# A change to a kernel

A Trainium2 kernel in Tile. Each change is traced through the code before it is run; then its result is given, and at the end why.

## The inputs

From the reference program:

~~~python
D_MODEL = 1024
BATCH = 1
SEQ = 1024
DEPTH = 1
DEC_BATCH = 8
DEC_SEQ = 8
PAST_LEN = 512
PAGE_SIZE = 128
N_BRANCH = 4
MIX_W = D_MODEL // 4
SB_HEADS = 4
SB_HD = MIX_W // SB_HEADS
SB_BLOCK = 128
SB_BIAS_INIT = -7.0
CONV_W = 3
RW_HD = 64
RW_HEADS = MIX_W // RW_HD
RW_DECAY_LORA = 32
RW_A_LORA = 32
RW_G_LORA = 64
RW_COLS = 3 * MIX_W + RW_DECAY_LORA + RW_A_LORA + RW_G_LORA
RW_GN_EPS = 64e-5
CHUNK = 128
SGU_GROUPS = 4
SGU_GD = MIX_W // SGU_GROUPS
N_MEM = 256
X_HEADS = 4
X_HD = D_MODEL // X_HEADS
D_FF = 4 * D_MODEL
ALPHA = (2 * DEPTH) ** 0.25
BETA = (8 * DEPTH) ** -0.25
LN_EPS = 1e-5
OFF_B = 3 * MIX_W
OFF_C = 6 * MIX_W
OFF_D = OFF_C + RW_COLS
IN_COLS = OFF_D + 2 * MIX_W
kernel_name = 'stickbreak_conv_rwkv7_sgu_hybrid_step'
~~~

The reference program's inputs, by name, type and shape:

~~~text
x_prompt: float32 [1, 1024, 1024]
x_sample: float32 [8, 8, 1024]
mem_prompt: float32 [1, 256, 1024]
cache_k: float32 [1, 40, 128, 4, 64]
cache_v: float32 [1, 40, 128, 4, 64]
page_table: int32 [8, 4]
cache_mem_k: float32 [1, 8, 256, 4, 256]
cache_mem_v: float32 [1, 8, 256, 4, 256]
state_conv: float32 [1, 8, 2, 256]
state_wkv: float32 [1, 8, 4, 64, 64]
state_shift: float32 [1, 8, 896]
w_in: float32 [1, 1024, 2944]
sb_bias: float32 [1, 4]
w_gate: float32 [1, 1024, 4096]
b_gate: float32 [1, 4096]
w_branch: float32 [1, 4, 256, 1024]
w_o: float32 [1, 1024, 1024]
conv_w: float32 [1, 3, 256]
rw_mu: float32 [1, 896]
rw_w0: float32 [1, 256]
rw_w2: float32 [1, 32, 256]
rw_a0: float32 [1, 256]
rw_a2: float32 [1, 32, 256]
rw_g2: float32 [1, 64, 256]
rw_kk: float32 [1, 256]
rw_ka: float32 [1, 256]
rw_rk: float32 [1, 4, 64]
rw_gn_g: float32 [1, 256]
rw_gn_b: float32 [1, 256]
sgu_ln_g: float32 [1, 256]
sgu_ln_b: float32 [1, 256]
sgu_ws: float32 [1, 4, 128, 128]
sgu_b: float32 [1, 4, 128]
w_mq: float32 [1, 1024, 1024]
w_mk: float32 [1, 1024, 1024]
w_mv: float32 [1, 1024, 1024]
w_mo: float32 [1, 1024, 1024]
w_up: float32 [1, 1024, 4096]
w_down: float32 [1, 4096, 1024]
ln1_g: float32 [1, 1024]
ln1_b: float32 [1, 1024]
ln2_g: float32 [1, 1024]
ln2_b: float32 [1, 1024]
ln3_g: float32 [1, 1024]
ln3_b: float32 [1, 1024]
~~~

## The kernel

This version passes the check below. Parts that the changes do not touch are left out, as marked.

~~~python
from contextlib import ExitStack
import numpy as np
import concourse.bass as bass
import concourse.tile as tile
from concourse import mybir
F32 = mybir.dt.float32
F32R = mybir.dt.float32r
I32 = mybir.dt.int32
AF = mybir.ActivationFunctionType
ALU = mybir.AluOpType
AX = mybir.AxisListType
PSUM = bass.MemoryType.PSUM
DRAM = bass.MemoryType.DRAM
T = 1088
NP = 1024
CH = ((0, 384), (384, 384), (768, 320))
DEC = float(np.exp(-0.5))
ALPHA = float(2.0 ** 0.25)
C_BG, C_CONV, C_MU, C_W0, C_A0, C_KK, C_KA, C_RK, C_GNG, C_GNB, C_SB = 0, 32, 38, 45, 47, 49, 51, 53, 55, 57, 59
NVEC = 63
CTEMPS = 7
ABUFS = 4
EARLY, LATE = (1, 3), (2, 0)
HR = (slice(0, 64), slice(64, 128))
def sv(a, x):
    return a.rearrange("p (s x) -> p s x", x=x)
class Kern:
    def __init__(self, ctx, tc, I, O, dbg=None):
        self.ctx, self.tc, self.nc, self.I, self.O, self.dbg = ctx, tc, tc.nc, I, O, dbg
        self.wk2 = False
    def pool(self, name, bufs=1, **kw):
        if kw.get("space") is not DRAM:
            kw["reuse_waits"] = "tile"
        return self.tc.tile_pool(name=name, bufs=bufs, **kw)
    def g(self, name, shape=None, pool=None, dtype=F32):
        return (pool or self.gp).tile(shape or [128, 1152], dtype, name=name, tag="g")
    def mm_ps(self, name="mm"):
        self.mmi += 1
        return self.mmp[self.mmi % len(self.mmp)].tile([128, 512], F32, name=name, tag="mm")
    def wk_ps(self, name="wk", tag="wk"):
        return self.psw.tile([128, 512], F32, name=name, tag=tag, bufs=2 if tag == "wk" and self.wk2 else None)
    def act_tables(self, *after):
        ld = self.nc.scalar.preload_act_table_set("natural_log_exp_and_others")
        for a in after:
            self.tc.add_manual_dep(ld.ins, a.ins.name, mybir.DependencyInfo(mybir.DependencyClass.NoSync, mybir.DependencyReason.DATA),
                                   reason="the functions before it are in another set")
    def split_w(self, src, eng=None, pool=None):
# ... lines 48 to 53 left out
        raw = self.wraw.tile([128, 1024], F32, name="wraw", tag="raw")
        nc.sync.dma_start(raw, src)
        hi = ph.tile([128, 1024], F32R, name="whi", tag="hi")
        lo = pl.tile([128, 1024], F32R, name="wlo", tag="lo")
        nc.scalar.copy(hi, raw)
        (eng or self.lo_eng).tensor_sub(lo, raw, hi.bitcast(F32))
        return hi, lo
    def gemm_b(self, ps, n, w, x, kts=8, first=True, last=True):
        nc = self.nc
        steps = []
        for kt in range(kts):
            (wh, wl), (xh, xl) = w(kt), x(kt)
            steps += [(wh, xh), (wh, xl), (wl, xh)]
        for i, (a, b) in enumerate(steps):
            nc.tensor.matmul(ps[:, :n], a, b, start=first and i == 0, stop=last and i == len(steps) - 1)
    def gemm_a(self, ps, n, t, act, w, kts=8):
        nc = self.nc
        steps = []
        for kt in range(kts):
            ah, al = act(kt, t)
            wh, wl = w(kt)
            steps += [(ah, wh), (ah, wl)] if t == 8 else [(ah, wh), (al, wh), (ah, wl)]
        for i, (a, b) in enumerate(steps):
            nc.tensor.matmul(ps[:, :n], a, b, start=i == 0, stop=i == len(steps) - 1)
    @staticmethod
    def chunk_act(hi, lo):
        def f(kt, t):
            c, o = (2, 256) if t == 8 else (t // 3, (t % 3) * 128)
            return hi[c][:, kt, o:o + 128], (None if t == 8 else lo[c][:, kt, o:o + 128])
        return f
    def split_act(self, ps, hi, lo, c, kt, off, n):
        nc = self.nc
        nc.scalar.copy(hi[c][:, kt, off:off + n], ps)
        nc.vector.tensor_sub(lo[c][:, kt, off:off + n], ps, hi[c][:, kt, off:off + n].bitcast(F32))
        e = off + n
        if c == 2 and e == 320:
            nc.vector.tensor_copy(hi[2][:, kt, 320:384], lo[2][:, kt, 256:320].bitcast(F32))
    def run(self):
        tc, nc, I, O = self.tc, self.nc, self.I, self.O
# ... lines 93 to 100 left out
        ident = self.ident = const.tile([128, 128], F32, name="ident")
        vec = self.vec = const.tile([128, NVEC], F32, name="vec")
        eps = self.eps = const.tile([128, 4], F32, name="eps")
# ... lines 104 to 111 left out
        self.hC = self.dr.tile([128, 7, 1097], F32, name="hC")
        self.hD = self.dr.tile([128, 9, 512], F32, name="hD")
        self.qk = self.dr.tile([4, 128, T], F32, name="qk")
        self.vA = self.dr.tile([2, 128, 1152], F32, name="vA")
        self.br = [self.dr.tile([2, 128, T], F32, name=f"br{i}") for i in range(4)]
        self.early = {i: self.dr.tile([8, 128, T], F32, name=f"gate{i}") for i in EARLY}
        self.mkv = self.dr.tile([2, 128, 2048], F32, name="mkv")
        self.bonus = self.dr.tile([128, 2, T], F32, name="bonus")
        self.x1d = self.dr.tile([9, 128, 1024], F32, name="x1d")
# ... lines 121 to 124 left out
        cc = s_c.enter_context(self.pool("cC", side="right"))
        self.psw = s_c.enter_context(self.pool("psc", 1, space=PSUM))
# ... lines 127 to 141 left out
        self.psw = s_a.enter_context(self.pool("psA", 1, space=PSUM))
# ... lines 143 to 164 left out
        self.psw = s_m.enter_context(self.pool("psg", 3, space=PSUM))
# ... lines 166 to 169 left out
        self.psw = ctx.enter_context(self.pool("psw2", 4, space=PSUM))
        self.rest(act, w)
    def load_x(self, c):
        nc, I = self.nc, self.I
        n = CH[c][1]
        for k in range(8):
            rv = self.ct("xraw").rearrange("p r n -> p (r n)")[:, :n]
            nc.sync.dma_start(rv, I[f"x{c}"][:, k, :])
            nc.scalar.copy(self.xhi[c][:, k, :n], rv)
            nc.vector.tensor_sub(self.xlo[c][:, k, :n], rv, self.xhi[c][:, k, :n].bitcast(F32))
        if c == 2:
            nc.vector.tensor_copy(self.xhi[2][:, :, 320:384], self.xlo[2][:, :, 256:320].bitcast(F32))
    def h_tile(self, src, chunks=(0, 1, 2), w=None):
        hi, lo = w or self.split_w(src)
        for c in chunks:
            c0, n = CH[c]
            ps = self.mm_ps()
            self.gemm_b(ps, n, lambda kt: (hi[:, kt * 128:kt * 128 + 128], lo[:, kt * 128:kt * 128 + 128]),
                        lambda kt: (self.xhi[c][:, kt, :n], self.xlo[c][:, kt, :n]))
            yield c, c0, n, ps
    def h_a(self):
        nc, I, O = self.nc, self.I, self.O
# ... lines 192 to 215 left out
        for pr in range(2):
            nc.gpsimd.dma_start(self.vA[pr], st[pr].rearrange("p a b -> p (a b)"))
            nc.gpsimd.dma_start(O["v"][pr], st[pr].rearrange("p a b -> p (a b)"))
    def sb_chunk(self, ps, w, bias, carry, mask):
        nc = self.nc
        z, e = (self.ab.tile([128, 512], F32, name=x, tag=x) for x in ("z", "e"))
# ... lines 222 to 232 left out
        nc.vector.tensor_tensor_scan(rev, rev, rev, carry if carry is not None else 0.0, op0=ALU.add, op1=ALU.max)
# ... lines 234 to 236 left out
    def transpose_sb(self, blocks):
        nc = self.nc
        dst = self.ab.tile([128, 4, 128], F32, name="wT", tag="wT")
        nb, rows = len(blocks), blocks[0].shape[-1]
        ps = self.psw.tile([128, 512], F32, name="wtp", tag="wtp", bufs=1)
        for j, b in enumerate(blocks):
            nc.tensor.transpose(ps[:rows, j * 128:j * 128 + 128], b, self.ident)
        nc.vector.tensor_copy(dst[:rows, :nb, :], ps[:rows, :nb * 128].rearrange("p (j q) -> p j q", q=128))
        return dst
    def branch_a(self, ca):
        nc, I = self.nc, self.I
        am = ca.tile([128, 518], F32, name="am")
        nc.sync.dma_start(am, I["amask"])
        pt = ca.tile([128, 40], I32, name="pt")
        nc.sync.dma_start(pt, I["page_table"])
        ptf = ca.tile([128, 40], F32, name="ptf")
# ... lines 253 to 255 left out
        rows = ca.tile([128, 40], I32, name="rows")
        nc.vector.tensor_copy(rows, ptf)
        own = []
        for pr in range(2):
            qs = ca.tile([128, 64], F32, name="qs", tag="qs", bufs=2)
            nc.sync.dma_start(qs, self.qk[pr][:, NP:T])
            qb = ca.tile([128, 4, 4, 16], F32, name=f"qb{pr}")
# ... lines 263 to 266 left out
            kv = ca.tile([128, 192], F32, name=f"kv{pr}")
            nc.sync.dma_start(kv[:, 0:64], self.qk[2 + pr][:, NP:T])
            nc.sync.dma_start(kv[0:64, 64:192], self.vA[pr][0:64, NP:1152])
            qc = ca.tile([128, 8, 16], F32, name=f"qc{pr}")
# ... lines 271 to 273 left out
        bias = ca.tile([128, 1], F32, name="sbb")
# ... lines 275 to 277 left out
        wP = ca.tile([128, 4, 8, 2, 16], F32, name="wP")
        for pr in range(2):
# ... lines 280 to 282 left out
            kT, v = self.gp.tile([128, NP], F32, name="kT", tag="kT"), self.gp.tile([128, 8, 128], F32, name="v", tag="v")
            nc.sync.dma_start(kT, self.qk[2 + pr][:, 0:NP])
            nc.sync.dma_start(v.rearrange("p a b -> p (a b)"), self.vA[pr][:, 0:NP])
            for i4 in range(2):
                qT = self.gp.tile([128, 512], F32, name="qT", tag="qT")
                nc.sync.dma_start(qT, self.qk[pr][:, i4 * 512:i4 * 512 + 512])
                yo = self.ab.tile([128, 4, 128], F32, name="yo", tag="yo", bufs=1)
                for i in range(4 * i4, 4 * i4 + 4):
# ... lines 291 to 293 left out
                    for o in range(i // 4 * 512, -1, -512):
                        w = min(512, n - o)
                        zps = [self.psw.tile([128, 512], F32, name="z", tag="z", bufs=1) for _ in range(2)]
                        for hh in range(2):
                            nc.tensor.matmul(zps[hh][:, :w], qT[HR[hh], i % 4 * 128:i % 4 * 128 + 128], kT[HR[hh], o:o + w], start=True, stop=True)
                        for hh in range(2):
# ... lines 300 to 302 left out
                            wT = self.ab.tile([128, 4, 128], F32, name="wT", tag="wT")
# ... lines 304 to 309 left out
                yT = self.ab.tile([128, 512], F32, name="wT", tag="wT")
                nc.vector.tensor_copy(yT, self.transpose_sb([yo[:, j, :] for j in range(4)]))
                nc.gpsimd.dma_start(self.br[0][pr, :, i4 * 512:i4 * 512 + 512], yT)
    def transpose_sb(self, blocks):
        ps = self.psw.tile([128, 512], F32, name="wtp", tag="wtp", bufs=1)
        for j, b in enumerate(blocks):
            self.nc.tensor.transpose(ps[:b.shape[-1], j * 128:j * 128 + 128], b, self.ident)
        return ps
    def gather(self, t, src, rows, j):
        self.nc.gpsimd.indirect_dma_start(t, None, src, bass.IndirectOffsetOnAxis(ap=rows[:, j:j + 1], axis=0))
    def sample_a(self, s4, own, bias, am, rows, wP):
        nc, I = self.nc, self.I
        zp = self.psw.tile([128, 512], F32, name="zp", tag="d", bufs=1)
        q32 = lambda pr, s: own[pr][0][:, 2 * s4 + s // 2, 2 * (s % 2):2 * (s % 2) + 2, :].rearrange("p a b -> p (a b)")
        for p in range(2):
            for j in range(4):
                for s in (2 * p, 2 * p + 1):
                    kp = self.ab.tile([128, 256], F32, name="kp", tag="kp", bufs=3)
# ... lines 328 to 333 left out
        for pr in range(2):
            nc.tensor.matmul(zo[64 * pr:64 * pr + 64, 0:64], own[pr][2][:, 64 * s4:64 * s4 + 64], own[pr][1][:, 0:64], start=True, stop=True)
        m0 = 256 + 128 * s4
        wo, S = self.sb_chunk(zo[:, 0:64], 64, bias, None, (0, 64, am[:, m0:m0 + 64], am[:, m0 + 64:m0 + 128]))
# ... lines 338 to 340 left out
        dst = wP.rearrange("p u a s r -> p (u a) s r").rearrange("p (c t) s r -> p c (t s) r", t=2)
        for par in range(2):
            nc.vector.tensor_copy(dst[:, :, 3 * par, :], src[:, :, par, :])
        wTo = self.ab.tile([64, 128], F32, name="wTo", tag="yos", bufs=2)
        nc.vector.tensor_copy(wTo, self.transpose_sb([wo[:, 0:64]])[0:64, 0:128])
        y = self.psw.tile([128, 512], F32, name="ysp", tag="d", bufs=1)
        for pr in range(2):
            nc.tensor.matmul(y[64 * pr:64 * pr + 64, 0:128], wTo[:, 64 * pr:64 * pr + 64], own[pr][1][0:64, 64:192], start=True, stop=False)
        for s in range(4):
            vp = self.ab.tile([128, 4, 256], F32, name="vp", tag="vp", bufs=1)
# ... lines 351 to 356 left out
        ys = self.ab.tile([128, 128], F32, name="ys", tag="yos", bufs=2)
        nc.vector.tensor_copy(ys, y[:, 0:128])
        ps = self.transpose_sb([ys])
        yo = self.ab.tile([128, 64], F32, name="yos", tag="yos", bufs=2)
        for hh in range(2):
            nc.vector.tensor_copy(sv(yo[HR[hh]], 8), ps[HR[hh], 0:128].rearrange("p (s h q) -> p s h q", h=2, q=8)[:, :, hh, :])
        nc.gpsimd.dma_start(self.br[0][:, :, NP + 32 * s4:NP + 32 * s4 + 32].rearrange("r p n -> p r n"), yo.rearrange("p (r n) -> p r n", r=2))
    def branch_b(self):
        nc, I, O, db = self.nc, self.I, self.O, self.db
        for pr in range(2):
# ... lines 367 to 370 left out
            stc = self.sm.tile([128, 16], F32, name="stc", tag="stc")
# ... lines 372 to 382 left out
            cv = self.sm.tile([128, 9, 2], F32, name="cv", tag="cv")
# ... lines 384 to 398 left out
    def h_d(self):
        nc, I = self.nc, self.I
        for half in range(2):
            w = [self.split_w(I["w_d"][half * 2 + j]) for j in range(2)]
            wd = lambda kt: tuple(a[:, (kt % 4) * 256:(kt % 4) * 256 + 256] for a in w[kt // 4])
            for t0 in (0, 4, 8):
# ... lines 405 to 415 left out
                P = 128 if t0 < 8 else 64
                nc.gpsimd.dma_start(self.hD[:P, t0:t0 + nt, half * 256:half * 256 + 256], st[:P, :nt])
    def branch_d(self, dp):
        nc, I, O = self.nc, self.I, self.O
        gb = dp.tile([128, 2, 256], F32, name="sgln")
        nc.sync.dma_start(gb.rearrange("p a b -> p (a b)"), I["sgu_ln"])
        sb = dp.tile([128, 8], F32, name="sgub")
        nc.sync.dma_start(sb, I["sgu_b"])
        ws = dp.tile([128, 4, 128], F32, name="ws")
        nc.sync.dma_start(ws.rearrange("p a b -> p (a b)"), I["sgu_ws"])
        w8 = dp.tile([64, 4, 64], F32, name="ws8")
        nc.sync.dma_start(w8.rearrange("p a b -> p (a b)"), I["sgu_ws8"])
        tm = dp.tile([128, 192], F32, name="tmask")
# ... lines 429 to 431 left out
        for t0, nt in ((0, 4), (4, 4), (8, 1)):
            P, w, b0 = (128, ws, 0) if t0 < 8 else (64, w8, 4)
            u, v = (dp.tile([128, 4, 256], F32, name=x, tag=x) for x in ("du", "dv"))
# ... lines 435 to 443 left out
            for g in range(4):
                e = slice(64 * g, 64 * g + 64)
                ps = self.psw.tile([128, 512], F32, name="dg", tag="d", bufs=1)
# ... lines 447 to 449 left out
            for pr in range(2):
                ps = self.psw.tile([128, 512], F32, name="dtr", tag="d", bufs=1)
# ... lines 452 to 454 left out
                yT = dp.tile([128, 512], F32, name="yTD", tag="yTD")
                nc.scalar.copy(yT[:, :n], ps[:, :n])
                nc.gpsimd.dma_start(self.br[3][pr, :, t0 * 128:t0 * 128 + n], yT[:, :n])
    def layer_norm(self, d, P, n, g, b):
        nc = self.nc
        ng = (n + 511) // 512
        st = self.sm.tile([128, 2, 6], F32, name="bn", tag="bn")
        for i in range(ng):
            nc.vector.bn_stats(st[:P, i, :], d[:, i * 512:min(n, i * 512 + 512)])
        mv = self.sm.tile([128, 2], F32, name="mv", tag="bnmv")
        nc.vector.bn_aggr(mv[:P], st[:P, :ng, :])
        rs = self.sm.tile([128, 3], F32, name="rs", tag="bnrs")
# ... lines 467 to 472 left out
    def ct(self, name, tag="t"):
        return self.tp.tile([128, 2, 264], F32, name=name, tag=tag, bufs=CTEMPS if tag == "t" else 4)
    def cf(self, name, n, tag="t"):
        return self.ct(name, tag).rearrange("p r n -> p (r n)")[:, :2 * n].rearrange("p (r n) -> p r n", n=n)
    def h_c(self, cc):
        nc, I, O = self.nc, self.I, self.O
        sh0 = cc.tile([128, 56], F32, name="sh0")
        shn = cc.tile([128, 7, 9], F32, name="shn")
        nc.sync.dma_start(sh0, I["shift0"])
        st, w = {}, {}
        def head(m):
            st[m] = t = self.g("stC", pool=self.db)
            nc.vector.memset(t[:, 0:1], 0.0)
            nc.vector.tensor_copy(sv(t[:, 1025:1097], 9)[:, :, 0:1], sh0[:, 8 * m:8 * m + 8].rearrange("p (s x) -> p s x", x=1))
        def part(m, chunks):
            smp = sv(st[m][:, 1025:1097], 9)
            for c, c0, n, ps in self.h_tile(None, chunks, w[m]):
                k = min(n, NP - c0)
                nc.scalar.copy(st[m][:, 1 + c0:1 + c0 + k], ps[:, :k])
                if k < n:
                    nc.scalar.copy(smp[:, :, 1:9], sv(ps[:, k:n], 8))
        def tail(m):
            nc.vector.tensor_copy(shn[:, m, 0:1], st[m][:, 1024:1025])
            nc.vector.tensor_copy(shn[:, m, 1:9].rearrange("p (s x) -> p s x", x=1), sv(st[m][:, 1025:1097], 9)[:, :, 8:9])
            nc.gpsimd.dma_start(self.hC[:, m], st[m][:, :1097])
# ... lines 498 to 513 left out
    def branch_c(self, cc):
        nc, I, O = self.nc, self.I, self.O
        vec = self.vec
        self.cc = cc
        cm = self.cm = cc.tile([128, 648], F32, name="cmask")
        self.lw = cc.tile([128, 256], F32, name="lw")
        self.smask = cc.tile([128, 320], F32, name="smask")
        self.omu = cc.tile([128, 7], F32, name="omu")
# ... lines 522 to 525 left out
        self.S = [cc.tile([128, 2, 2, 64], F32, name=f"S{i}") for i in range(2)]
# ... lines 527 to 529 left out
        TT = self.TT = cc.tile([128, 8, 128], F32, name="TT")
# ... lines 531 to 548 left out
        for hh in range(2):
            nc.gpsimd.dma_start(O["p_wkv"][HR[hh]], self.S[0][HR[hh], :, hh, :])
    def c_pre(self, c):
        nc, vec, cc = self.nc, self.vec, self.cc
        smp = c == 4
        n, x, o, w = (64, 8, 1025, 72) if smp else (256, 64, 256 * c, 257)
        ns = n // x
        V = lambda q, pr: vec[:, q + pr:q + pr + 1]
# ... lines 557 to 559 left out
        def shifted(m, k, name, tag="t"):
            raw, xs = self.ct("raw"), self.cf(name, n, tag)
            nc.sync.dma_start(raw[:, :k, :w], self.hC[:, m:m + k, o:o + w])
            for i in range(k):
                mu, om = vec[:, C_MU + m + i:C_MU + m + i + 1], self.omu[:, m + i:m + i + 1]
                if smp:
                    cur, prev, out = sv(raw[:, i, 0:72], 9)[:, :, 1:9], sv(raw[:, i, 0:72], 9)[:, :, 0:8], sv(xs[:, i], 8)
                else:
                    cur, prev, out = raw[:, i, 1:n + 1], raw[:, i, 0:n], xs[:, i]
                nc.scalar.mul(out, prev, mu)
                nc.vector.scalar_tensor_tensor(out, cur, om, out, op0=ALU.mult, op1=ALU.add)
            return xs
        def headsum(a):
            ps = self.wk_ps("hs")
            nc.tensor.matmul(ps[:, :2 * n].rearrange("p (r n) -> p r n", n=n), self.bones, a, start=True, stop=True)
            return ps[:, :2 * n].rearrange("p (r n) -> p r n", n=n)
        xl = shifted(6, 1, "xl")[:, 0]
        tl = d["tl"] = cc.tile([128, 256], F32, name="tl", tag="tl", bufs=3)
# ... lines 578 to 581 left out
        for rows, dst, b in ((slice(0, 32), sg, C_W0), (slice(32, 64), a, C_A0)):
# ... lines 583 to 589 left out
        for pr in range(2):
            nc.vector.tensor_tensor_scan(sg[:, pr], self.smask[:, 256:320] if smp else self.smask[:, 0:256], sg[:, pr], 0.0, op0=ALU.mult, op1=ALU.add)
        Pp = flat(self.ct("Pp"))[:, :2 * ns * (x + 1)].rearrange("p (s x) -> p s x", x=x + 1)
        pc = d["pc"] = cc.tile([128, 2, 8], F32, name="pc", tag="pc", bufs=2)
# ... lines 594 to 598 left out
        else:
# ... lines 600 to 605 left out
            nc.gpsimd.tensor_copy(pc[:, :, 4:5], m4[:, :, 0:1])
        nc.scalar.activation(pc[:, :, 0:8 if smp else 5], pc[:, :, 0:8 if smp else 5], AF.Exp, scale=-DEC)
        nc.scalar.activation(sx, Pp[:, :, 1:x + 1], AF.Exp, scale=DEC)
        nc.scalar.activation(Pp, Pp, AF.Exp, scale=-DEC)
        Pi = sg
        kk, rn = self.cf("kkv", n), self.cf("rn", n)
        for pr in range(2):
            nc.scalar.mul(kk[:, pr], k[:, pr], V(C_KK, pr))
        nc.scalar.activation(rn, kk, AF.Square)
        ps = headsum(rn)
        nc.vector.tensor_scalar(rn, ps, 1e-24, None, op0=ALU.max)
        self.rsqrt(rn, self.cf("rs", n), kk, nc.gpsimd)
        at, bh, kh, v = (self.cf(q, n, "v") for q in ("at", "bh", "kh", "v"))
        rt = flat(cc.tile([128, 2, 256], F32, name="rt", tag="rt", bufs=2))[:, :2 * n].rearrange("p (r n) -> p r n", n=n)
        nc.vector.scalar_tensor_tensor(by(at), by(kk), -1.0, Pp[:, :, 0:x], op0=ALU.mult, op1=ALU.mult)
        nc.gpsimd.tensor_mul(bh, kk, a)
        nc.vector.tensor_mul(bh, bh, Pi)
        for pr in range(2):
            nc.vector.tensor_scalar(a[:, pr], a[:, pr], 1.0, V(C_KA, pr), op0=ALU.subtract, op1=ALU.mult)
        nc.vector.scalar_tensor_tensor(k, a, 1.0, k, op0=ALU.add, op1=ALU.mult)
        nc.gpsimd.tensor_mul(kh, k, Pi)
        r = shifted(0, 2, "xr")
        nc.vector.tensor_mul(by(rt), by(r), Pp[:, :, 1:x + 1])
        for pr in range(2):
            nc.vector.scalar_tensor_tensor(r[:, pr], r[:, pr], V(C_RK, pr), k[:, pr], op0=ALU.mult, op1=ALU.mult)
        raw = self.ct("raw")
        nc.sync.dma_start(raw[:, :, :w], self.hC[:, 4:6, o:o + w])
        for i in range(2):
            mu, om = vec[:, C_MU + 4 + i:C_MU + 5 + i], self.omu[:, 4 + i:5 + i]
            if smp:
                cur, prev, out = sv(raw[:, i, 0:72], 9)[:, :, 1:9], sv(raw[:, i, 0:72], 9)[:, :, 0:8], sv(v[:, i], 8)
            else:
# ... lines 638 to 641 left out
        nc.vector.tensor_mul(r, ps, v)
        c0 = NP if smp else 256 * c
        nc.gpsimd.dma_start(self.bonus[:, :, c0:c0 + n], r)
        d.update(at=at, bh=bh, kh=kh, v=v, rt=rt)
        return d
    def rsqrt(self, s, r, out, eng=None):
        nc = self.nc
        eng = eng or nc.vector
        nc.scalar.activation(r, s, AF.Ln)
        nc.scalar.activation(r, r, AF.Exp, scale=-0.5)
        nc.vector.tensor_mul(s, s, r)
        eng.tensor_mul(out, out, r)
        nc.vector.tensor_mul(s, s, r)
        nc.vector.tensor_scalar(s, s, -0.5, 1.5, op0=ALU.mult, op1=ALU.add)
        nc.vector.tensor_mul(out, out, s)
    def c_blocks(self, d):
        nc, cm, cc = self.nc, self.cm, self.cc
        smp = d["c"] == 4
        nblk, nb = (1, 64) if smp else (2, 128)
        at, bh, kh, rt, v = (d[q] for q in ("at", "bh", "kh", "rt", "v"))
        tok = d["tok"] = cc.tile([128, 4, 3, 128], F32, name="tok", tag="tok", bufs=2)
        Mrb = d["Mrb"] = cc.tile([128, 4, 2, 128], F32, name="Mrb", tag="Mrb", bufs=2)
        X = d["X"] = cc.tile([128, 4, 2, 2, 64], F32, name="X", tag="X", bufs=2)
        Y = d["Y"] = cc.tile([128, 2, 256], F32, name="Y", tag="Y", bufs=2)
        L = d["L"] = cc.tile([128, 4, 2, 128], F32, name="L", tag="L", bufs=2)
        if smp:
            nc.gpsimd.memset(L, 0.0)
        lt, le = (cm[:64, 512:576], cm[:64, 576:640]) if smp else (cm[:, 128:256], cm[:, 256:384])
        lte = cm[:64, 512:640].rearrange("p (m t) -> p m t", t=64) if smp else cm[:, 128:384].rearrange("p (m t) -> p m t", t=128)
        for pr in range(2):
            for b in range(nblk):
                pb, cs = 2 * pr + b, slice(128 * b, 128 * b + nb)
                ps = self.wk_ps("tk")
                for i, s in enumerate((at, bh, kh, v)):
                    nc.tensor.transpose(ps[:nb, i * 128:i * 128 + 128], s[:, pr, cs], self.ident)
                nc.scalar.copy(tok[:nb, pb].rearrange("p k f -> p (k f)"), ps[:nb, 128:512])
                nc.scalar.copy(X[:nb, pb, :, 1, :], ps[:nb, 0:128].rearrange("p (h i) -> p h i", h=2))
                g = self.psw.tile([128, 2, 4, 128], F32, name="gr", tag="gr")
                for j, (p, q) in enumerate(((bh, at), (kh, at), (kh, rt), (bh, rt))):
                    for hh in range(2):
                        nc.tensor.matmul(g[:nb, hh, j, :nb], p[HR[hh], pr, cs], q[HR[hh], pr, cs], start=True, stop=True)
                m2 = lambda m: m[:, None, :].to_broadcast([nb, 2, nb])
                lm = cc.tile([128, 2, 2, 128], F32, name="lm", tag="lm", bufs=2)
                nc.vector.tensor_mul(L[:nb, pb, :, :nb], g[:nb, :, 0, :nb], m2(lt))
                nc.vector.tensor_mul(lm[:nb, :, :, :nb], g[:nb, :, 1:3, :nb], lte[:, None].to_broadcast([nb, 2, 2, nb]))
                nc.vector.tensor_mul(Mrb[:nb, pb, :, :nb], g[:nb, :, 3, :nb], m2(le))
                xy = self.wk_ps("xy")
                vtok = tok[:nb, pb, 2]
                for hh in range(2):
                    nc.tensor.matmul(xy[:nb, HR[hh]], lm[:nb, hh, 0, :nb], vtok[:, HR[hh]], start=True, stop=True)
                for hh in range(2):
                    nc.tensor.matmul(xy[HR[hh], 128:128 + nb], vtok[:, HR[hh]], lm[:nb, hh, 1, :nb], start=True, stop=True)
                nc.scalar.copy(X[:nb, pb, :, 0, :], xy[:nb, 0:128].rearrange("p (h i) -> p h i", h=2))
                nc.scalar.copy(Y[:, pr, cs], xy[:, 128:128 + nb])
    def c_solve(self, d):
        nc, cc, c = self.nc, self.cc, d["c"]
        L = d["L"]
        Ld = self.dr.tile([4, 8, 32, 32], F32, name="Ld", tag=f"Ld{c}")
        Li = cc.tile([128, 32, 32], F32, name="Li", tag="Li")
        Ti = cc.tile([128, 8, 32], F32, name="Ti", tag="Ti")
        tp = cc.tile([128, 8, 32], F32, name="tpr", tag="tpr")
        for q in range(4):
            nc.sync.dma_start(Ld[q].rearrange("i s t -> s i t"), L[32 * q:32 * q + 32, :, :, 32 * q:32 * q + 32].rearrange("s b h t -> s (b h) t"))
        for e in range(4):
            nc.sync.dma_start(Li[32 * e:32 * e + 32], Ld.rearrange("q i s t -> (q i) s t"))
        if c < 4:
            Lf = L.rearrange("p b h t -> p (b h) t")
            nc.gpsimd.tensor_mul(Lf, Lf, self.cm[:, None, 384:512].to_broadcast([128, 8, 128]))
# ... lines 710 to 712 left out
        for t in range(1, 32):
            h = t // 4 + 1
            tv = tf[:, :h * (t + 1)].rearrange("p (a s) -> p a s", s=t + 1)
            nc.vector.tensor_mul(tv, Ti[:, 0:h, 0:t + 1], Li[:, 0:t + 1, t:t + 1].rearrange("p s o -> p o s").to_broadcast([128, h, t + 1]))
            nc.vector.tensor_reduce(Ti[:, 0:h, t:t + 1], tv, axis=AX.X, op=ALU.add)
        Td = self.dr.tile([4, 8, 8, 4, 32], F32, name="Td", tag=f"Td{c}")
        for e in range(4):
            nc.sync.dma_start(Td[:, :, :, e, :].rearrange("q i l t -> (q i) l t"), Ti[32 * e:32 * e + 32])
        TT = self.TT
        for q in range(4):
            nc.sync.dma_start(TT[32 * q:32 * q + 32, :, 32 * q:32 * q + 32], Td[q].rearrange("i l e t -> (l e) i t"))
    def c_uw(self, d):
        nc, cc = self.nc, self.cc
        smp = d["c"] == 4
        nblk, nb = (1, 64) if smp else (2, 128)
        TT, X, L = self.TT, d["X"], d["L"]
        WT = d["WT"] = cc.tile([128, 2, 256], F32, name="WT", tag="WT")
        work = [(pr, b, 2 * pr + b) for pr in range(2) for b in range(nblk)]
        if not smp:
            for pr, b, pb in work:
                p1 = self.wk_ps("u1")
                for hh in range(2):
                    nc.tensor.matmul(p1[:, hh * 128:hh * 128 + 128], TT[:, 2 * pb + hh, :], X[:, pb, hh].rearrange("p k f -> p (k f)"), start=True, stop=True)
                e1 = cc.tile([128, 2, 128], F32, name="e1", tag="e1")
                nc.scalar.copy(e1.rearrange("p h f -> p (h f)"), p1[:, 0:256])
                p2 = self.wk_ps("u2")
                for hh in range(2):
                    nc.tensor.matmul(p2[:, hh * 128:hh * 128 + 128], L[:, pb, hh, :], e1[:, hh, :], start=True, stop=True)
                xv = X[:, pb].rearrange("p h k f -> p (h k f)")
                nc.vector.tensor_add(xv, xv, p2[:, 0:256])
        for pr, b, pb in work:
            cs = slice(128 * b, 128 * b + nb)
            ps = self.wk_ps("uw")
            for hh in range(2):
                nc.tensor.matmul(ps[:nb, HR[hh]], TT[:nb, 2 * pb + hh, :nb], X[:nb, pb, hh, 0, :], start=True, stop=True)
            for hh in range(2):
                nc.tensor.matmul(ps[HR[hh], 128:128 + nb], X[:nb, pb, hh, 1, :], TT[:nb, 2 * pb + hh, :nb], start=True, stop=True)
            nc.scalar.copy(X[:nb, pb, :, 0, :], ps[:nb, 0:128].rearrange("p (h i) -> p h i", h=2))
            nc.scalar.copy(WT[:, pr, cs], ps[:, 128:128 + nb])
    def c_chain(self, d):
        nc, cc = self.nc, self.cc
        cols = lambda pr: slice(64 * pr, 64 * pr + 64)
        wide = lambda pr: slice(128 * pr, 128 * pr + 128)
        tok, Mrb, WT, rt, Y, pc = (d[q] for q in ("tok", "Mrb", "WT", "rt", "Y", "pc"))
        U = d["X"].rearrange("p (r b) h k i -> p b r h k i", b=2)
        flat = lambda a: a.rearrange("p h i -> p (h i)")
        S, S2 = self.S
        for hh in range(2):
            nc.vector.tensor_mul(S2[HR[hh], :, hh, :], S[HR[hh], :, hh, :], pc[HR[hh], :, 4:5].to_broadcast([64, 2, 64]))
        S, S2 = S2, S
        for kx in range(4):
            b, q, ts = kx // 2, HR[kx % 2], slice(64 * kx, 64 * kx + 64)
            SA = cc.tile([128, 2, 2, 64], F32, name="SA", tag="SA", bufs=2)
            st = self.psa.tile([128, 2, 512], F32, name="st", tag="st")
            yps, sn = st[:, 0, 256:384], st[:, 1, 0:256]
            for pr in range(2):
                nc.tensor.matmul(st[q, 0, wide(pr)], WT[:, pr, ts], flat(S[:, pr]), start=True, stop=True)
            nc.vector.tensor_add(SA[q], st[q, 0, 0:256].rearrange("p (r h i) -> p r h i", r=2, h=2), U[q, b, :, :, 0, :])
            tmp = cc.tile([128, 2, 64], F32, name="tmpS", tag="tmpS")
            for hh in range(2):
                nc.gpsimd.tensor_mul(tmp[HR[hh]], S[HR[hh], :, hh, :], pc[HR[hh], :, kx:kx + 1].to_broadcast([64, 2, 64]))
            for pr in range(2):
                nc.tensor.matmul(sn[:, wide(pr)], tok[q, 2 * pr + b, 1], tok[q, 2 * pr + b, 2], start=pr == 0, stop=False)
            for pr in range(2):
                nc.tensor.matmul(yps[:, cols(pr)], flat(S[:, pr]), rt[:, pr, ts], start=pr == 0, stop=False)
            for pr in range(2):
                nc.tensor.matmul(sn[:, wide(pr)], tok[q, 2 * pr + b, 0], flat(SA[q, pr]), start=False, stop=pr == 1)
            for pr in range(2):
                for hh in range(2):
                    nc.vector.scalar_tensor_tensor(S2[HR[hh], pr, hh, :], sn[HR[hh], 128 * pr + 64 * hh:128 * pr + 64 * hh + 64], pc[HR[hh], pr, kx:kx + 1],
                                                   tmp[HR[hh], pr, :], op0=ALU.mult, op1=ALU.add)
            for pr in range(2):
                for hh in range(2):
                    nc.tensor.matmul(yps[HR[hh], cols(pr)], SA[q, pr, hh, :], Mrb[q, 2 * pr + b, hh, q], start=False, stop=pr == 1)
            nc.vector.tensor_add(Y[:, :, ts], Y[:, :, ts], yps.rearrange("p (r t) -> p r t", t=64))
            S, S2 = S2, S
        self.S = [S, S2]
    def c_sample(self, d):
        nc, I, O, cm, cc = self.nc, self.I, self.O, self.cm, self.cc
        tok, Mrb, X, WT, rt, Y, pc = (d[q] for q in ("tok", "Mrb", "X", "WT", "rt", "Y", "pc"))
        for pr in range(2):
            S0, wx = self.ct("S0").rearrange("p r n -> p (r n)")[:, 0:512].rearrange("p (s i) -> p s i", i=64), \
# ... lines 795 to 800 left out
            st = self.psa.tile([128, 2, 512], F32, name="sas", tag="st")
            snp = self.psw.tile([128, 2, 4, 128], F32, name="snp", tag="gr")[:, 0].rearrange("p a b -> p (a b)")
            SA = cc.tile([128, 128], F32, name="SAs", tag="SA", bufs=2)
            for hh in range(2):
                R = HR[hh]
                for s in range(8):
                    nc.tensor.matmul(st[0:64, hh, 0:64], wx[R, 64 * s:64 * s + 64], S0[R, s, :], start=s == 0, stop=s == 7)
                    nc.tensor.matmul(yps[R, 8 * s:8 * s + 8], S0[R, s, :], rt[R, pr, 8 * s:8 * s + 8], start=s == 0, stop=s == 7)
                nc.vector.tensor_add(SA[0:64, R], st[0:64, hh, 0:64], X[0:64, 2 * pr, hh, 0, :])
                nc.tensor.matmul(ym[R, 0:64], SA[0:64, R], Mrb[0:64, 2 * pr, hh, 0:64], start=True, stop=True)
                for i, (src, lh) in enumerate(((SA[0:64, R], tok[0:64, 2 * pr, 0, R]), (tok[0:64, 2 * pr, 2, R], tok[0:64, 2 * pr, 1, R]))):
                    ex = self.ct("ex").rearrange("p r n -> p (r n)")[0:64, 0:512]
                    nc.vector.tensor_mul(ex.rearrange("p (s e) -> p s e", e=64), src[:, None, :].to_broadcast([64, 8, 64]),
                                         cm[0:64, 640:648, None].to_broadcast([64, 8, 64]))
                    nc.tensor.matmul(snp[R], lh, ex, start=i == 0, stop=i == 1)
            nc.vector.tensor_add(S0, S0, snp.rearrange("p (s i) -> p s i", i=64))
            nc.vector.tensor_mul(S0, S0, pc[:, pr, :, None].to_broadcast([128, 8, 64]))
            nc.gpsimd.dma_start(O["s_wkv"][pr], S0.rearrange("p s i -> p (s i)"))
            for p in (yps, ym):
                nc.vector.tensor_add(Y[:, pr, 0:64], Y[:, pr, 0:64], p[:, 0:64])
    def c_norm(self, d):
        nc, vec, cc, n = self.nc, self.vec, self.cc, d["n"]
        V = lambda q, pr: vec[:, q + pr:q + pr + 1]
        c0 = NP if d["c"] == 4 else 256 * d["c"]
        Y = d["Y"][:, :, :n]
        q, q2 = (cc.tile([128, 2, 2, 128], F32, name=x, tag="lm", bufs=2).rearrange("p a b c -> p (a b c)")[:, :2 * n]
                 .rearrange("p (r n) -> p r n", n=n) for x in ("gnq", "gnr"))
        bo = cc.tile([128, 2, 256], F32, name="bor", tag="bor")[:, :, :n]
        nc.sync.dma_start(bo, self.bonus[:, :, c0:c0 + n])
        ps = self.wk_ps("gn")
        pv = ps[:, :2 * n].rearrange("p (r n) -> p r n", n=n)
        nc.tensor.matmul(pv, self.bones, Y, start=True, stop=True)
        nc.vector.scalar_tensor_tensor(Y, pv, -1.0 / 64, Y, op0=ALU.mult, op1=ALU.add)
        nc.scalar.activation(q, Y, AF.Square)
        ps = self.wk_ps("gn")
        pv = ps[:, :2 * n].rearrange("p (r n) -> p r n", n=n)
        nc.tensor.matmul(pv, self.bones, q, start=True, stop=True)
        nc.vector.tensor_scalar(q, pv, 1.0 / 64, 64e-5, op0=ALU.mult, op1=ALU.add)
        self.rsqrt(q, q2, Y)
        for pr in range(2):
            nc.scalar.activation(Y[:, pr], Y[:, pr], AF.Identity, scale=V(C_GNG, pr), bias=V(C_GNB, pr))
        nc.gpsimd.tensor_add(Y, Y, bo)
        ps = self.wk_ps("gt")
        for pr in range(2):
            nc.tensor.matmul(ps[:, pr * n:pr * n + n], self.lw[64:128, 128 * pr:128 * pr + 128], d["tl"][64:128, :n], start=True, stop=True)
        nc.vector.tensor_mul(Y, Y, ps[:, :2 * n].rearrange("p (r n) -> p r n", n=n))
        nc.gpsimd.dma_start(self.br[2][:, :, c0:c0 + n].rearrange("r p n -> p r n"), Y)
    def mem_kv(self, mp):
        nc, I, O = self.nc, self.I, self.O
        mh, ml = [], []
        for j in range(2):
            raw = self.wraw.tile([128, 1024], F32, name="mraw", tag="raw")
            nc.sync.dma_start(raw, I["memT"][j])
            h = mp.tile([128, 4, 256], F32R, name=f"memh{j}")
            l = mp.tile([128, 4, 256], F32R, name=f"meml{j}")
# ... lines 856 to 861 left out
        for m in range(16):
# ... lines 863 to 865 left out
            st = mp.tile([128, 256], F32, name="mst", tag="mst", bufs=2)
# ... lines 867 to 870 left out
            else:
# ... lines 872 to 875 left out
                st = mp.tile([128, 256], F32, name="mst", tag="mst", bufs=2)
# ... lines 877 to 882 left out
    def load_br(self, pool, i):
        nc = self.nc
        bh = [self.g("bhi", pool=pool, dtype=F32R) for _ in range(2)]
        bl = [self.g("blo", pool=pool, dtype=F32R) for _ in range(2)]
        for c, (c0, n) in enumerate(CH):
            raw = self.wraw.tile([128, 1024], F32, name="braw", tag="raw")
            rv = raw[:, :2 * n].rearrange("p (k n) -> p k n", n=n)
            nc.sync.dma_start(rv, self.br[i][:, :, c0:c0 + n].rearrange("k p n -> p k n"))
            for k in range(2):
                nc.scalar.copy(bh[k][:, c0:c0 + n], rv[:, k, :])
                nc.vector.tensor_sub(bl[k][:, c0:c0 + n], rv[:, k, :], bh[k][:, c0:c0 + n].bitcast(F32))
        return bh, bl
    def gate_w(self, i, m):
        nc, I = self.nc, self.I
        w = self.split_w(I["w_gate"][8 * i + m])
        raw = self.wraw.tile([128, 1024], F32, name="pwr", tag="raw")[:, :256]
        nc.sync.dma_start(raw, I["w_br"][i, m])
        ph = self.pw.tile([128, 256], F32R, name="pwh", tag="pwh", bufs=2)
        pl = self.pw.tile([128, 256], F32R, name="pwl", tag="pwl", bufs=2)
        nc.scalar.copy(ph, raw)
        nc.vector.tensor_sub(pl, raw, ph.bitcast(F32))
        return w, (ph, pl)
    def gate_tile(self, i, m, br, pp_ps, sgp, early=False, w=None):
        nc, I = self.nc, self.I
        bh, bl = br
        (hi, lo), (ph, pl) = w or self.gate_w(i, m)
        for c, (c0, n) in enumerate(CH):
# ... lines 910 to 916 left out
            sg = sgp.tile([128, 384], F32, name="sg", tag="sg", bufs=2 if early else 3)
            b = 8 * i + m
            if early:
                r, d = sg[:, :n], sgp.tile([128, 384], F32, name="sd", tag="sd", bufs=2)[:, :n]
# ... lines 921 to 932 left out
    def gate_early(self, pool, i):
        w = self.gate_w(i, 0)
        br = self.load_br(pool, i)
        for m in range(8):
            for c, (cs, p) in enumerate(self.gate_tile(i, m, br, lambda: self.mm_ps("pp"), pool, True, None if m else w)):
                self.nc.sync.dma_start(self.early[i][m, :, cs], p)
                yield c
    def gates(self, w3):
        nc, I, mp = self.nc, self.I, self.mp
# ... lines 942 to 944 left out
        def add(i, m):
            if i == LATE[0]:
                mix.append(self.g("mix", pool=self.xp))
                nc.sync.dma_start(mix[m][:, :T], self.early[EARLY[0]][m])
                ad = self.sp.tile([128, T], F32, name="add", tag="add", bufs=2)
                nc.sync.dma_start(ad, self.early[EARLY[1]][m])
                nc.gpsimd.tensor_add(mix[m][:, :T], mix[m][:, :T], ad)
            for cs, p in self.gate_tile(i, m, br, lambda: self.wk_ps("pp"), self.sp, w=None if i != LATE[0] or m else w):
                nc.gpsimd.tensor_add(mix[m][:, cs], mix[m][:, cs], p)
                yield
# ... lines 955 to 974 left out
    def new_act(self):
        hi = [self.ap.tile([128, 8, 384], F32R, name=f"ah{c}") for c in range(3)]
        lo = [self.ap.tile([128, 8, 384 if c < 2 else 320], F32R, name=f"al{c}") for c in range(3)]
        return hi, lo
    def split_mix(self, mix, act, c):
        nc = self.nc
        hi, lo = act
        c0, n = CH[c]
        for m in range(8):
            src = mix[m][:, c0:c0 + n]
            nc.scalar.copy(hi[c][:, m, :n], src)
            nc.vector.tensor_sub(lo[c][:, m, :n], src, hi[c][:, m, :n].bitcast(F32))
            if c == 2:
                nc.vector.tensor_copy(hi[2][:, m, 320:384], lo[2][:, m, 256:320].bitcast(F32))
    def out_proj(self, act, wsrc, xsrc, lnw, spill=None, w0=None):
# ... lines 990 to 994 left out
        for half in range(2):
# ... lines 996 to 998 left out
            for t in range(9):
                P = 128 if t < 8 else 64
# ... lines 1001 to 1007 left out
                if t == 8:
                    ex = self.exp.tile([64, 512], F32, name="ex8", tag="ex8", bufs=1)
# ... lines 1010 to 1021 left out
    def norm_rows(self, d, P, g, b):
        nc = self.nc
        st = self.sm.tile([128, 2, 6], F32, name="bn", tag="bn")
        for i in range(2):
            nc.vector.bn_stats(st[:P, i, :], d[:, i * 512:i * 512 + 512])
        mv = self.sm.tile([128, 2], F32, name="mv", tag="bnmv")
        nc.vector.bn_aggr(mv[:P], st[:P])
        rs = self.sm.tile([128, 2], F32, name="rs", tag="bnrs")
# ... lines 1030 to 1037 left out
    def to_act(self, act, y, t):
        nc = self.nc
        hi, lo = act
        P = 128 if t < 8 else 64
# ... lines 1042 to 1053 left out
    def softmax(self, ps, name="pT"):
        nc, sm = self.nc, self.pm
        v = ps.rearrange("p (h k) -> p h k", k=256)
        mx = sm.tile([128, 2], F32, name="mx", tag="mx", bufs=2)
        nc.vector.tensor_reduce(mx, v, axis=AX.X, op=ALU.max)
        nc.vector.tensor_scalar(mx, mx, -0.0625, None, op0=ALU.mult)
        p = sm.tile([128, 2, 256], F32, name="p", tag="p", bufs=2)
        su = sm.tile([128, 2], F32, name="su", tag="su", bufs=2)
# ... lines 1062 to 1070 left out
        pT = sm.tile([128, 4, 128], F32, name=name, tag=name, bufs=2 if name == "pT" else 1)
        nc.scalar.copy(pT.rearrange("p a b -> p (a b)"), tp)
        return pT
    def sample_x(self, qs, split):
        nc, I, pm = self.nc, self.I, self.pm
        sel = pm.tile([64, 32], F32, name="sel")
        nc.sync.dma_start(sel, I["sel"])
        z = pm.tile([128, 512], F32, name="zs")
        def own(src, name):
            t = self.gp.tile([128, 4, 4, 64], F32R, name=name, tag="g")
            nc.vector.memset(t.rearrange("p a s x -> p (a s x)").bitcast(F32), 0.0)
            t4 = t.rearrange("p (a b) s x -> p a b s x", b=2)
            for s4 in range(4):
                v, c = src(s4), 8 * s4
                nc.scalar.copy(t4[:, :, :, s4, c:c + 8], v)
                nc.vector.tensor_sub(t4[:, :, :, s4, 32 + c:40 + c], v, t4[:, :, :, s4, c:c + 8].bitcast(F32))
            return t
        parts = [(s2, hp) for s2 in range(2) for hp in range(2)]
        for s2, hp in parts:
# ... lines 1090 to 1099 left out
            r, lo = slice(64 * s2 + 32 * hp, 64 * s2 + 32 * hp + 32), pm.tile([128, 512], F32, name="slo", tag="p", bufs=2)
# ... lines 1101 to 1103 left out
        for s2, hp in parts:
# ... lines 1105 to 1114 left out
            o = pm.tile([128, 512], F32, name="so", tag="p", bufs=2)
# ... lines 1116 to 1120 left out
    def rest(self, act, w):
        nc, I, O, ctx = self.nc, self.I, self.O, self.ctx
# ... lines 1123 to 1129 left out
        mk, mv = pm.tile([128, 8, 256], F32, name="mk"), pm.tile([128, 2, 1024], F32, name="mv")
# ... lines 1131 to 1134 left out
        at = self.new_act()
        qs = pm.tile([128, 8, 64], F32, name="qs")
# ... lines 1137 to 1146 left out
        def split(ps, n, c, o, ks):
            nc.scalar.copy(at[0][c][:, ks, o:o + n], ps)
            nc.vector.tensor_sub(at[1][c][:, ks, o:o + n], ps, at[0][c][:, ks, o:o + n].bitcast(F32))
# ... lines 1150 to 1177 left out
        def up(m, pool):
            h_, l_ = self.g("fh", pool=fp, dtype=F32R), self.g("fl", pool=pool, dtype=F32R)
            hi, lo = self.split_w(I["w_up"][m])
            for c, (c0, n) in enumerate(CH):
# ... lines 1182 to 1184 left out
                r = rp.tile([128, 384], F32, name="r", tag="r")
# ... lines 1186 to 1191 left out
        def down(ms, hl, last=None):
            w = [self.split_w(I["w_down"][m]) for m in ms]
            act = lambda kt, t: tuple(a[:, t * 128:t * 128 + 128] for a in hl[kt])
            for t in (range(9) if not last else (8, *range(8))):
                P = 128 if t < 8 else 64
                for half in range(2):
# ... lines 1198 to 1204 left out
                    if t == 8:
                        ex = self.exp.tile([64, 512], F32, name="ex8", tag="ex8", bufs=1)
# ... lines 1207 to 1215 left out
        gb = [self.ap.tile([128, 1024], F32, name=x, tag="ah0" if i else "al0") for i, x in enumerate(("lng", "lnb"))]
# ... lines 1217 to 1219 left out
def _ktiles(w, m):
    M = w.shape[1]
    return w.reshape(8, 128, M // m, m).transpose(2, 1, 0, 3)
def _consts():
# ... lines 1224 to 1228 left out
    cm = np.zeros((128, 648), f)
# ... lines 1230 to 1253 left out
    return {"sel": np.tile(np.eye(32, dtype=f), (2, 1)), "cmask": cm, "amask": am, "tmask": tm, "smask": np.tile(sm, (128, 1)), "teye": te.reshape(128, 8, 32), "ident": np.eye(128, dtype=f)}
def _prep(a):
# ... lines 1256 to 1280 left out
    d["page_table"] = np.concatenate([np.tile(pt.reshape(1, 32), (128, 1)), np.repeat(pt.T, 32, 0)], 1)
# ... lines 1282 to 1285 left out
    rep = lambda v: np.tile(v.reshape(1, -1), (128, 1))
# ... lines 1287 to 1300 left out
    sb[:64, 4:8] = np.tile(b[:8], (8, 1))
# ... lines 1302 to 1307 left out
_OUTS = {"y": (T, 1024), "kT": (2, 128, T), "v": (2, 128, 1152), "mkT": (128, 8, 256), "mv": (128, 2, 1024), "conv": (2, 128, 18),
# ... lines 1309 to 1327 left out
def _build(tc, ins, outs):
    with ExitStack() as ctx:
        Kern(ctx, tc, ins, outs).run()
def kernel(**inputs):
    import concourse.bacc as bacc
    from concourse.bass_utils import run_bass_kernel_spmd
    arrays = _prep({k: np.asarray(v) for k, v in inputs.items()})
    nc = bacc.Bacc("TRN2", target_bir_lowering=False, num_devices=1)
    ins = {k: nc.dram_tensor(f"in_{k}", v.shape, mybir.dt.from_np(v.dtype), kind="ExternalInput").ap() for k, v in arrays.items()}
    outs = {k: nc.dram_tensor(f"out_{k}", s, F32, kind="ExternalOutput").ap() for k, s in _OUTS.items()}
    with tile.TileContext(nc) as tc:
        _build(tc, ins, outs)
    r = run_bass_kernel_spmd(nc, [{f"in_{k}": v for k, v in arrays.items()}], core_ids=[0])
    return _post({k: r.results[0][f"out_{k}"] for k in _OUTS})
~~~

## The check

Each version is built for the chip and then run in the instruction-level simulator with its race detector on. The run must end, and the outputs must be finite and agree with the reference within bounds. A version can fail by a data race, a semaphore race, a deadlock, NaN or inf, wrong values, a read of memory that it has not written, or a refusal by the build. The simulator fills memory that was never written with NaN and refuses most reads of bytes that still belong to an earlier tile. Tile gives a tile its slot at its first write; tiles of one tag take their slots in the order in which the code first writes them, while other ready work may be reordered; a deadlock over slots is found when the kernel is built.

## Change 1, to the kernel above

~~~diff
--- before.py
+++ after.py
@@ -660,13 +660,12 @@
         nblk, nb = (1, 64) if smp else (2, 128)
         at, bh, kh, rt, v = (d[q] for q in ("at", "bh", "kh", "rt", "v"))
         tok = d["tok"] = cc.tile([128, 4, 3, 128], F32, name="tok", tag="tok", bufs=2)
-        Mrb = d["Mrb"] = cc.tile([128, 4, 2, 128], F32, name="Mrb", tag="Mrb", bufs=2)
         X = d["X"] = cc.tile([128, 4, 2, 2, 64], F32, name="X", tag="X", bufs=2)
         Y = d["Y"] = cc.tile([128, 2, 256], F32, name="Y", tag="Y", bufs=2)
-        L = d["L"] = cc.tile([128, 4, 2, 128], F32, name="L", tag="L", bufs=2)
+        LM = cc.tile([128, 4, 2, 2, 128], F32, name="LM", tag="LM", bufs=2)
+        L, Mrb = d["L"], d["Mrb"] = LM[:, :, :, 0, :], LM[:, :, :, 1, :]
         if smp:
             nc.gpsimd.memset(L, 0.0)
-        lt, le = (cm[:64, 512:576], cm[:64, 576:640]) if smp else (cm[:, 128:256], cm[:, 256:384])
         lte = cm[:64, 512:640].rearrange("p (m t) -> p m t", t=64) if smp else cm[:, 128:384].rearrange("p (m t) -> p m t", t=128)
         for pr in range(2):
             for b in range(nblk):
@@ -676,15 +675,13 @@
                     nc.tensor.transpose(ps[:nb, i * 128:i * 128 + 128], s[:, pr, cs], self.ident)
                 nc.scalar.copy(tok[:nb, pb].rearrange("p k f -> p (k f)"), ps[:nb, 128:512])
                 nc.scalar.copy(X[:nb, pb, :, 1, :], ps[:nb, 0:128].rearrange("p (h i) -> p h i", h=2))
-                g = self.psw.tile([128, 2, 4, 128], F32, name="gr", tag="gr")
-                for j, (p, q) in enumerate(((bh, at), (kh, at), (kh, rt), (bh, rt))):
-                    for hh in range(2):
-                        nc.tensor.matmul(g[:nb, hh, j, :nb], p[HR[hh], pr, cs], q[HR[hh], pr, cs], start=True, stop=True)
-                m2 = lambda m: m[:, None, :].to_broadcast([nb, 2, nb])
                 lm = cc.tile([128, 2, 2, 128], F32, name="lm", tag="lm", bufs=2)
-                nc.vector.tensor_mul(L[:nb, pb, :, :nb], g[:nb, :, 0, :nb], m2(lt))
-                nc.vector.tensor_mul(lm[:nb, :, :, :nb], g[:nb, :, 1:3, :nb], lte[:, None].to_broadcast([nb, 2, 2, nb]))
-                nc.vector.tensor_mul(Mrb[:nb, pb, :, :nb], g[:nb, :, 3, :nb], m2(le))
+                for hh in range(2):
+                    g = self.psw.tile([128, 4, 128], F32, name="gr", tag="gr", bufs=2)
+                    for j, (p, q) in enumerate(((bh, at), (bh, rt), (kh, at), (kh, rt))):
+                        nc.tensor.matmul(g[:nb, j, :nb], p[HR[hh], pr, cs], q[HR[hh], pr, cs], start=True, stop=True)
+                    nc.vector.tensor_mul(LM[:nb, pb, hh, :, :nb], g[:nb, 0:2, :nb], lte)
+                    nc.vector.tensor_mul(lm[:nb, hh, :, :nb], g[:nb, 2:4, :nb], lte)
                 xy = self.wk_ps("xy")
                 vtok = tok[:nb, pb, 2]
                 for hh in range(2):
@@ -701,12 +698,11 @@
         Ti = cc.tile([128, 8, 32], F32, name="Ti", tag="Ti")
         tp = cc.tile([128, 8, 32], F32, name="tpr", tag="tpr")
         for q in range(4):
-            nc.sync.dma_start(Ld[q].rearrange("i s t -> s i t"), L[32 * q:32 * q + 32, :, :, 32 * q:32 * q + 32].rearrange("s b h t -> s (b h) t"))
+            nc.sync.dma_start(Ld[q].rearrange("(b h) s t -> s b h t", h=2), L[32 * q:32 * q + 32, :, :, 32 * q:32 * q + 32])
         for e in range(4):
             nc.sync.dma_start(Li[32 * e:32 * e + 32], Ld.rearrange("q i s t -> (q i) s t"))
         if c < 4:
-            Lf = L.rearrange("p b h t -> p (b h) t")
-            nc.gpsimd.tensor_mul(Lf, Lf, self.cm[:, None, 384:512].to_broadcast([128, 8, 128]))
+            nc.gpsimd.tensor_mul(L, L, self.cm[:, None, None, 384:512].to_broadcast([128, 4, 2, 128]))
         nc.sync.dma_start(Ti, self.I["teye"])
         nc.vector.memset(Li.rearrange("p a b -> p (a b)")[:, 0::33], 1.0)
         tf = tp.rearrange("p a s -> p (a s)")
@@ -799,7 +795,7 @@
             nc.vector.tensor_copy(wx[:, 504:512], WT[:, pr, 56:64])
             yps, ym = self.wk_ps("yss"), self.wk_ps("ym")
             st = self.psa.tile([128, 2, 512], F32, name="sas", tag="st")
-            snp = self.psw.tile([128, 2, 4, 128], F32, name="snp", tag="gr")[:, 0].rearrange("p a b -> p (a b)")
+            snp = self.psw.tile([128, 512], F32, name="snp", tag="gr", bufs=2)
             SA = cc.tile([128, 128], F32, name="SAs", tag="SA", bufs=2)
             for hh in range(2):
                 R = HR[hh]
@@ -823,8 +819,7 @@
         V = lambda q, pr: vec[:, q + pr:q + pr + 1]
         c0 = NP if d["c"] == 4 else 256 * d["c"]
         Y = d["Y"][:, :, :n]
-        q, q2 = (cc.tile([128, 2, 2, 128], F32, name=x, tag="lm", bufs=2).rearrange("p a b c -> p (a b c)")[:, :2 * n]
-                 .rearrange("p (r n) -> p r n", n=n) for x in ("gnq", "gnr"))
+        q, q2 = self.cf("gnq", n), self.cf("gnr", n)
         bo = cc.tile([128, 2, 256], F32, name="bor", tag="bor")[:, :, :n]
         nc.sync.dma_start(bo, self.bonus[:, :, c0:c0 + n])
         ps = self.wk_ps("gn")
~~~

### Trace

1. The hunks, in order.
- `c_blocks` allocation: tags `Mrb` and `L` (2 buffers each) become one tag `LM` (2 buffers, `[128, 4, 2, 2, 128]`). `L` and `Mrb` become views at index 0 and 1 of dim 3. `lt, le` goes.
- `c_blocks` body: the two-bank `gr` tile becomes a one-bank tile per `hh` with `bufs=2`. The operand order becomes (bh,at), (bh,rt), (kh,at), (kh,rt), and three masked products become two per `hh`.
- `c_solve`: the `Ld` DMA is written with four dims, and the gpsimd mask multiply works on `L` directly.
- `c_sample`: `snp` becomes `[128, 512]` in `gr`, `bufs=2`.
- `c_norm`: `q, q2` move from tag `lm` in `cc` to `self.cf`, tag `t` in `tp` (7 buffers).

2. Space. Old `L` and `Mrb` each took 4*2*128*4 = 4096 bytes per partition, times 2 buffers: 16384 bytes in all. `LM` takes 4*2*2*128*4 = 8192, times 2: 16384. Tag `lm` keeps its 2048-byte tile and two buffers. `t` keeps its shape and count, so SBUF does not grow. In PSUM the old `gr` was 2*4*128*4 = 4096 bytes, two banks, one buffer. The new one is 2048 bytes, one bank, two buffers. The total is unchanged, and both users of `gr` name the new count.

3. Do the masks still meet the right products? `lte` has index 0 = `cm[:, 128:256]` and index 1 = `cm[:, 256:384]`, the old `lt` and `le`. `LM[:nb, pb, hh, :, :nb]` takes g 0 = bh·at with lt into `L`, and g 1 = bh·rt with le into `Mrb`. Formerly j=0 with lt gave `L` and j=3, which was (bh,rt), with le gave `Mrb`. `lm[:nb, hh, :, :nb]` takes g 2 = kh·at with lt and g 3 = kh·rt with le, as j=1 and j=2 did. For chunk 4, `cm[:64, 512:640]` split by 64 gives 512:576 and 576:640, again the old pair. All operands are [nb, 2, nb]: 128 or 64. Values match.

4. Banks and row tiles. For pr=0, b=0, hh=0 the four matmuls contract over partitions 0-63 into one `gr` slot, columns 0, 128, 256, 384. For hh=1 they contract over 64-127 into a second tile. Can two row tiles write one bank together, which the Trainium skill's PSUM page says must be kept apart? The first tile still has its vector readers pending when the second is first written, so the second takes the other slot. Before a slot returns (pb=1, hh=0), both `tensor_mul` readers of its old tile must finish, and each waits for the matmuls it reads. At the last block, pb=3, hh=1, the same holds. If hh=1 were to reuse a released slot early, the same read and release lie between. No pair of row tiles overlaps in one bank.

5. Does a `start=True` in the shared bank spoil another product? The PSUM page states that it clears bits, not data. All four matmuls are single, non-accumulating, and write disjoint columns, so nothing later adds onto them. VectorE reads one PSUM input (`g`) and one SBUF input (`lte`), which is legal. The matmul output is 128 columns, inside one bank.

6. Who writes `LM` before its reads? Chunks 0-3: pb runs 0..3, hh 0..1, and each write covers 2 by 128 columns on 128 partitions, so both views are whole. Chunk 4: pb is 0 and 2, with rows and columns 0:64 only. `nc.gpsimd.memset(L, 0.0)` covers all 128 partitions, four blocks, both heads of view 0, so the DMA of the four diagonal blocks meets zeros elsewhere. `Mrb` is not cleared, but `c_sample` reads `Mrb[0:64, 2 * pr, hh, 0:64]`, exactly the bytes written. Memset and product overlap inside one tile on two engines; Tile orders that write-after-write by its access tracking.

7. The `Ld` DMA. The source is [32, 4, 2, 32], with free strides 512 for b, 256 for h, 1 for t. The destination `Ld[q].rearrange("(b h) s t -> s b h t", h=2)` has 2048 for b, 1024 for h, 32 for s, 1 for t. Element i = 2b+h lands as before. Is a fourth dim too much? b and h fold on both sides (512 = 2*256, 2048 = 2*1024) to eight steps, the old three-dim form. Partitions come from dim 0 on the SBUF side, as the DMA page requires.

8. The gpsimd multiply: `L` and the broadcast `cm[:, None, None, 384:512]` are both [128, 4, 2, 128], partition plus three free dims, in SBUF. The output equals the input element for element. It must follow the four DMAs reading `L`; that write-after-read is on the same tile and tracked. It touches view 0 only, so `Mrb` keeps its values. `L[:, pb, hh, :]` in `c_uw` is still 128 contiguous floats, and `Mrb[q, 2 * pr + b, hh, q]` is 64 by 64.

9. Joined lifetimes. `L` used to end after `c_uw`; its slot now lives until `Mrb`'s last read in `c_chain` or `c_sample`. Can LM of chunk c+2 wait for ever? Its first write needs chain c finished. The old `Mrb` had two buffers, was first written in the same function and last read in the same chain, so an order of calls that starved `LM` would already have starved `Mrb`. The call order itself is left out; this argument does not need it.

10. `snp`: both `R` halves are written with 512 columns, start at i=0, stop at i=1, before the add reads all 128 partitions. Both halves contract over partitions 0:64, so they are one row tile. The old view was the same first 512 columns. `c_blocks` finishes with its `gr` tiles by its last `tensor_mul`, so they do not keep `snp` from a slot.

11. `q, q2` in tag `t`. `cf` takes 2n = 512 of 528 floats for n=256 and 128 for n=64, contiguous, so the matmul on `q` sees the same shape. `q` is first written by the Square activation, `q2` by the Ln in `rsqrt`; both are wholly written before reading, in allocation order.
Could they deadlock against `c_pre`? What `c_pre` returns is in `v`, or in `cc` (`rt`, `tl`, `pc`); its printed `t` tiles are not in `d`. Apart from `q2`, `c_norm` needs no later `t` tile between the writing of `q` and its last read, so its two slots are always released. `c_sample` calls `self.ct` too, so `tp` serves this phase. Lines of `branch_c` are left out; no printed line keeps a `t` tile across `c_norm`.

12. Weighing. No space growth, no changed value, no unwritten read and no new cyclic wait was found. The riskiest new access is the strided `L` view shared with `Mrb`, above all in chunk 4. The memset over the whole view, with `Mrb` read only in its written 64 by 64 part, closes it. Next is the move of `q, q2` into `t`, closed by their use ending within `c_norm`. The forecast is that the version passes.

Verdict before the run: it passes the check (chance of passing: 90 in 100).

### Result

The version passed the check.

## Why change 1 passed

A near version failed with a data race:

~~~text
PsumBankConflict: PSUM bank conflict (core 0): PE WRITE(gr_973) and the earlier PE WRITE(gr_973) both use PSUM bank 4, partitions 0-31, and nothing orders them: the earlier instruction is PE instruction #654 and engine PE is only synchronized with PE instructions through #605. PSUM collision: two Tensor Engine matmuls from different row tiles (stationary operands at SBUF partitions 0 and 64, tiling mode 64x128) write the same PSUM bank quadrant (partitions 0-127 and 0-127) without ordering. The PE array runs different row tiles of one tiling mode concurrently; on trn2 this is NRT error 1004 (PSUM_COLLISION) at 4 or more fp32 columns per matmul and silently wrong sums at 1-2 columns.
[cut]
~~~

From that version to this one:

~~~diff
--- before.py
+++ after.py
@@ -677,10 +677,10 @@
                 nc.scalar.copy(X[:nb, pb, :, 1, :], ps[:nb, 0:128].rearrange("p (h i) -> p h i", h=2))
                 lm = cc.tile([128, 2, 2, 128], F32, name="lm", tag="lm", bufs=2)
-                for p, dst in ((bh, LM[:nb, pb, :, :, :nb]), (kh, lm[:nb, :, :, :nb])):
-                    g = self.psw.tile([128, 2, 2, 128], F32, name="gr", tag="gr", bufs=2)
-                    for hh in range(2):
-                        for j, q in enumerate((at, rt)):
-                            nc.tensor.matmul(g[:nb, hh, j, :nb], p[HR[hh], pr, cs], q[HR[hh], pr, cs], start=True, stop=True)
-                    nc.vector.tensor_mul(dst, g[:nb, :, :, :nb], lte[:, None].to_broadcast([nb, 2, 2, nb]))
+                for hh in range(2):
+                    g = self.psw.tile([128, 4, 128], F32, name="gr", tag="gr", bufs=2)
+                    for j, (p, q) in enumerate(((bh, at), (bh, rt), (kh, at), (kh, rt))):
+                        nc.tensor.matmul(g[:nb, j, :nb], p[HR[hh], pr, cs], q[HR[hh], pr, cs], start=True, stop=True)
+                    nc.vector.tensor_mul(LM[:nb, pb, hh, :, :nb], g[:nb, 0:2, :nb], lte)
+                    nc.vector.tensor_mul(lm[:nb, hh, :, :nb], g[:nb, 2:4, :nb], lte)
                 xy = self.wk_ps("xy")
                 vtok = tok[:nb, pb, 2]
~~~

The easiest place to break was the `gr` PSUM tile, because two heads' operands sit at SBUF partitions 0 and 64 (`HR[hh]`) and so use different row tiles. The rule comes from the message and from the Trainium skill's PSUM page: two Tensor Engine writes from different row tiles of one tiling mode must not meet in one PSUM bank quadrant unordered.

The near version allocated `g` as `[128, 2, 2, 128]`, which is 2*2*128*4 = 2048 bytes, one bank, and looped `hh` inside it. Both heads wrote that bank with full 128-row outputs in chunks 0 to 3. The message names the pair: two writes to `gr_973` in bank 4, stationary operands at partitions 0 and 64, nothing ordering them. Disjoint columns do not help.

This version moves `for hh in range(2):` outside and allocates `g` as `[128, 4, 128]` inside it. Each tile is one bank and holds one head only. The two heads take separate slots, and a slot returns only after both `tensor_mul` readers of its previous tile, each of which waits for the matmuls it reads.

The earlier kernel was protected by shape: `g[:nb, hh, j, :nb]` in `[128, 2, 4, 128]` gave each head its own 2048-byte bank.

On a chip. No chip run of this version is shown, and a pass in the simulator leaves that open.

The trace in hindsight. The forecast was right. Step 4 decided it: it asked whether two row tiles could write one bank together and closed it with the per-head tile, the second slot and the readers before reuse. The near version's message confirms that hazard is real. Step 12 ranks the strided `L` view as the riskiest access, while the near version's failure shows that the closer call was the row tiles of step 4. Step 11 leans on left-out lines of `branch_c` and `c_pre`, while step 9 argues from the old `Mrb` tag and says that it does not need the call order; the pass settles that the build finds no slot deadlock from the joined `LM` lifetime or from `q, q2` in tag `t`.

To carry over. When a change repacks matmul outputs into smaller PSUM tiles, list for each bank quadrant the start partitions of the stationary operands that write it; in one tiling mode, operands at partitions 0 and 64 need separate bank quadrants, or an ordering between their writes, even when their columns are disjoint.
